# A change to a kernel

A Trainium2 kernel in raw Bass. Each change is traced through the code before it is run; then its result is given, and at the end why.

## The inputs

From the reference program:

~~~python
D_MODEL = 1024
BATCH = 1
SEQ = 512
DEPTH = 1
MEM_LEN = 256
A_HEADS = 4
A_QK_DIM = 64
A_V_DIM = 2 * A_QK_DIM
B_HEADS = 4
B_HEAD_DIM = 64
DILATED_PATTERNS = ((128, 1), (512, 4), (2048, 16))
DILATED_BLK = 128
C_HEADS = 4
C_HEAD_DIM = 64
IDX_HEADS = 8
IDX_DIM = 64
TOPK_MAX = 256
IN_SPLITS = (
    A_HEADS * 2 * A_QK_DIM,
    A_HEADS * 2 * A_QK_DIM,
    A_HEADS * A_V_DIM,
    B_HEADS * B_HEAD_DIM,
    B_HEADS * B_HEAD_DIM,
    B_HEADS * B_HEAD_DIM,
    C_HEADS * C_HEAD_DIM,
    C_HEADS * C_HEAD_DIM,
    C_HEADS * C_HEAD_DIM,
    IDX_HEADS * IDX_DIM,
    IDX_DIM,
    IDX_HEADS,
)
N_IN = 3656
MIX_WIDTH = A_HEADS * A_V_DIM + B_HEADS * B_HEAD_DIM + C_HEADS * C_HEAD_DIM
REL_BUCKETS = 32
REL_MAX_DIST = 2048
N_BIAS_HEADS = A_HEADS + B_HEADS + C_HEADS
MEM_HEADS = 4
MEM_HEAD_DIM = D_MODEL // MEM_HEADS
D_FF = 2816
CONV_WIDTH = 3
Q_BLK = 128
EPS = 1e-6
NEG = -1e30
DEPTH_2 = 2
RMS_EPS = 1e-6
MACARON_WEIGHT = 0.5
N_ODD = DEPTH_2 // 2
def setup_inputs(seed=0):
    out = dict(first_inputs(seed))
    for name, value in second_inputs(seed + 1).items():
        if name != "x":
            out[name + "_2"] = value
    return out
def setup_inputs(seed=0):
    import zlib
    import numpy as np
    out = dict(_drawn_inputs(seed))
    spreads = {}
    factors = {'lam_q1': 8.0,
     'norm_mem': 3.576,
     'pool_scale_2': 3.64,
     'mla_q_norm_g_2': 8.0,
     'mla_kv_norm_g_2': 8.0}
    for name, (base, spread) in spreads.items():
        noise = np.random.default_rng([zlib.crc32(name.encode()), seed]).standard_normal(out[name].shape)
        drawn = base * np.exp(spread * noise) if base else spread * noise
        out[name] = __import__('jax').numpy.asarray(drawn.astype(out[name].dtype))
    for name, factor in factors.items():
        out[name] = (out[name] * factor).astype(out[name].dtype)
    return out
~~~

## The kernel

This version passes the check below. Parts that the changes do not touch are left out, as marked.

~~~python
import math
from contextlib import ExitStack
import numpy as np
import concourse.bass as bass
from concourse import mybir
F32 = mybir.dt.float32
F32R = mybir.dt.float32r
ALU = mybir.AluOpType
ACT = mybir.ActivationFunctionType
AX_X = mybir.AxisListType.X
P = 128
D = 1024
DC = D // P
# ... lines 14 to 40 left out
AHEAD = 3
GROUPS, FIRST_TILE, DOWN_PACK, GROUP_AT = (6, 8, 8), (16, 0, 8), (2, 0, 1), (0, 6, 14)
SEVENS = ("ffn1", "ffn2", "ffn3")
FOLDS = (5, 6, 8)
CHUNK_BASE = [8 * _s + 12 * sum(_f < _s for _f in FOLDS) for _s in range(10)]
SLOTS, PACK_BASE, PAIRED, PAIR_BASE = 0, {}, {}, {}
_paired = _pairs = 0
for _name, _n in STREAM:
    _stage, _, _part = _name.rpartition("_")
    if _stage not in SEVENS:
        PACK_BASE[_name], PAIRED[_name] = SLOTS, _paired
# ... lines 52 to 64 left out
PRODUCTS = (
# ... lines 66 to 68 left out
BY_WEIGHT = (0, 3, 5, 6)
# ... lines 70 to 77 left out
OUT_BASE, _o = {}, 0
for _name, _n in OUTPUTS:
    OUT_BASE[_name] = _o
# ... lines 81 to 119 left out
def fourth(n, first, things=4):
# ... lines 121 to 129 left out
def value(i, step, const):
    return const if i is None else i * step + const
# ... lines 132 to 154 left out
def build_program(nc, A, out):
# ... lines 156 to 173 left out
    whi = put("whi", [P, 4, 8 * P], F32R)
    wlo = put("wlo", [P, 4, 8 * P], F32R)
# ... lines 176 to 185 left out
    small = put("small", [P, 96])
# ... lines 187 to 193 left out
    eps2_c = small[:, 66:67]
    last_norm = small[:, 94:96]
# ... lines 196 to 201 stand in the diff
    negmax = small[:, 68:74]
    expsum = small[:, 74:80]
    invsum = small[:, 80:86]
    idx_w = small[:, 24:56]
    top8 = small[:, 56:64]
    time_rows = small[:, 24:32]
    neg_times = small[:, 88:92]
    angle_rows, angles = small[:, 8:16], small[:, 16:20]
    angle_sq, angle_a, angle_b = small[:, 20:22], small[:, 22:24], small[:, 86:88]
# ... lines 211 to 369 left out
    rope = nc.alloc_sbuf_tensor_at("rope", [P, 2, T], F32, offset=tail_at)
# ... lines 371 to 373 left out
    ffn_hi = put("ffn_hi", [P, 8, T], F32R)
    raw_pair.append(put("raw_pair_odd", [P, 8, T]))
    ffn_lo = put("ffn_lo", [P, 8, T], F32R)
# ... lines 377 to 389 left out
    SUM_BANKS, FOLD_STAT = (6, 7), 5
    ps = ctx.enter_context(nc.psum_tensor("ps", [P, 8, T], F32))
    last_spread = [ps[:, bank, 0:T // 2] for bank in (4, 0)]
    STAT = 7
# ... lines 394 to 399 left out
    low_split = sem("low_split")
    packs_used = sem("packs_used")
    outs_done = sem("outs_done")
# ... lines 403 to 413 left out
    root_ready = sem("root_ready")
# ... lines 415 to 421 left out
    sums_made = sem("sums_made")
# ... lines 423 to 425 left out
    product_made = sem("product_made")
# ... lines 427 to 429 left out
    terms_copied = sem("terms_copied")
# ... lines 431 to 433 left out
    hidden_low = sem("hidden_low")
# ... lines 435 to 520 left out
    lat_arrived = sem("lat_arrived")
# ... lines 522 to 568 left out
        for side in range(2):
# ... lines 570 to 577 left out
    def _(sp):
# ... lines 579 to 597 left out
        def load_waves():
            sp.wait_ge(outs_done, OUT_BASE["pool_hyena"])
            for wave, name in ((cos_even, "dcos"), (sin_even, "dsin")):
                sp.dma_start(wave[:, :, :], A[name][:, 0:2, :]).then_inc(waves_arrived, 16)
            for wave, name in ((cos_i, "dcos"), (sin_i, "dsin")):
                for half in range(2):
                    src = A[name].rearrange("(r o) (f h) s -> o h r f s", o=2, h=2)[1][half][:, :, 0:256]
                    sp.dma_start(wave[64 * half:64 * (half + 1), :, 0, :], src).then_inc(inverse_waves_arrived, 16)
# ... lines 606 to 611 left out
        for n in range(2, mixed + 8):
            if n == behind(IK) + 3:
                sp.wait_ge(outs_done, behind(IK))
                sp.dma_start(proj[64:P, KEYS_AGAIN, :], proj[0:64, IK, :]).then_inc(keys_copied, 16)
# ... lines 616 to 623 left out
        def load_plain(n, wait, at):
            sp.wait_ge(low_split, wait)
            sp.dma_start(raw[:, n % 2, :], A["packs"][at]).then_inc(raw_arrived[n % 2], 16)
        def load_pair(name, g, p, i, wait):
            for part, to in enumerate((slice(1, 3), slice(0, 4, 3))):
# ... lines 629 to 631 left out
                if part == 0:
                    sp.wait_ge(low_split, wait)
                sp.dma_start(raw_pair[p % 2][:, to, :], src).then_inc(pair_arrived[p % 2], 16)
        def seven(name, after, last_order):
            for g, pairs in enumerate(GROUPS):
                base, down = PACK_BASE[f"{name}_up{g}"], PACK_BASE[f"{name}_down{g}"]
                with sp.Fori(0, pairs // 2 - 1) as i:
# ... lines 639 to 641 left out
                for d in range(DC):
                    load_plain(down + d, base if d < 2 else down + d - 1, DRAM_BASE[f"{name}_down"] + 3 * order[d] + DOWN_PACK[g])
                    if d == 1 and (g < 2 or after):
                        for p in range(2):
                            load_pair(name if g < 2 else after, g + 1 if g < 2 else 0, p, None, base + 4 * (pairs - 1 + p))
        for j in range(DC):
            load_plain(hyena + 16 + j, hyena + 15 + j, DRAM_BASE["pool_hyena_out"] + BY_PAIRS[j])
# ... lines 649 to 654 stand in the diff
            load_plain(n, n - 1, DRAM_BASE["mla_down"] + MLA_ORDER[n - mla])
        def load_heads(n, packs, columns):
            sp.wait_ge(low_split, n - 1)
            at = DRAM_BASE["mla_heads"]
            sp.dma_start(raw[:, n % 2, :].rearrange("p (s c) -> p s c", s=len(packs)),
                         A["packs"][at + packs[0]:at + packs[-1] + 1, :, columns].rearrange("s p c -> p s c")
# ... lines 661 to 670 left out
        sp.wait_ge(outs_done, OUT_BASE["mla_out"] + 1)
# ... lines 672 to 674 left out
        for half in range(2):
            cut = half_times(half)
            for d in range((DC, LATE)[half]):
                sp.wait_ge(renormed, DC * half + d + 1)
                sp.dma_start(out[:, d, cut], x[:, d, cut]).then_inc(stored, 16)
        sp.wait_ge(stored, 16 * 2 * DC)
    @block.gpsimd
    def _(pool):
        def split_low(n, i):
            pool.wait_ge(high_split, value(i, 4, n + 1))
            pool.tensor_tensor(wlo[:, n % 4, :], raw[:, n % 2, :], whi[:, n % 4, :].bitcast(F32),
                               ALU.subtract).then_inc(low_split, 1)
# ... lines 687 to 692 left out
        def split_pairs(first, pairs):
            with pool.Fori(0, pairs // 2) as i:
                for p in range(2):
                    for slot in range(4):
                        width = slot_width(slot)
                        pool.wait_ge(high_split, value(i, 8, first + 4 * p + slot + 1))
                        pool.tensor_tensor(wlo[:, slot, 0:width], slot_source(p, slot), whi[:, slot, 0:width].bitcast(F32),
                                           ALU.subtract).then_inc(low_split, 1)
# ... lines 701 to 723 left out
        cut = half_times(1)
# ... lines 725 to 727 left out
    def _(pe):
        def wait_bank(phase, i, step, j):
            n = OUT_BASE[phase] + j - 3
            if i is not None or n > 0:
                pe.wait_ge(outs_done, value(i, step, n))
        def pack(phase, i, per_body, j, target, rhs, chunk0=0, chunks=8, total=8, ready=None, order=None, inside=None):
# ... lines 734 to 736 left out
            for at, b in enumerate(order or range(chunks)):
# ... lines 738 to 740 left out
                wh = whi[:, j % 4, b * P:(b + 1) * P]
                wl = wlo[:, j % 4, b * P:(b + 1) * P]
# ... lines 743 to 748 left out
        def stats(s, bank=STAT):
            pe.wait_ge(squares_summed, 8 * (s + 1))
            if s:
                pe.wait_ge(root_ready, s)
            if s == 3:
                pe.wait_ge(both_sums, 1)
                pe.matmul(ps[:, 6, :], ones[:, :], sumsq[:, :], start=True, stop=True).then_inc(norm_sums, 1)
            source = gained_sq if s == 3 else sumsq
            pe.matmul(ps[:, bank, :], ones[:, :], source[:, :], start=True, stop=True).then_inc(stats_ready, 1)
        def project(phase, outputs, rhs, ready, s=None, n=T):
# ... lines 759 to 768 left out
        def project_out(phase, rhs, ready, packs_each=1, total=8, order=None, taken=None):
            with pe.Fori(0, 2) as i:
                for j in range(4):
# ... lines 772 to 774 left out
                    for c in range(packs_each):
                        pack(phase, i, 4 * packs_each, packs_each * j + c, ps[:, j, :], rhs, chunk0=8 * c,
                             chunks=min(8, total - 8 * c), total=total, ready=ready if j == 0 else None, order=order)
        def attend(A_, scores, turn_blocks, product, extra=None):
# ... lines 779 to 794 left out
        for _ in range(WARM_UPS):
            pe.matmul(ps[:, STAT, 0:P], ones[:, :], ones[:, :], start=True, stop=True)
        for step in range(DC + LAG):
            for n in range(FIRST):
# ... lines 799 to 801 left out
                wh, wl = [w[:, n, k * P:(k + 1) * P] for w in (whi, wlo)]
# ... lines 803 to 934 left out
        def memory_pack(p):
# ... lines 936 to 942 left out
            for k in range(DC):
                wh, wl = [w[:, p % 4, k * P:(k + 1) * P] for w in (whi, wlo)]
# ... lines 945 to 1059 left out
        for t in range(QT):
            if t + 1 < QT:
                filters(t + 1)
            for k, c in enumerate(FILT_ORDER):
                pe.wait_ge(filt_squared, 4 * t + k + 1)
                pe.matmul(ps[:, 4 + c // 2, :], ones[:, :], filt_sq[t % 2][:, c * T:(c + 1) * T],
                          start=(t == 0 and c % 2 == 0), stop=(t == QT - 1 and c % 2 == 1),
                          skip_group_check=True).then_inc(squares_taken, 1)
# ... lines 1068 to 1113 left out
        def inverse(o, h, tiles=(0, 1)):
            bank = 6 - 4 * h
            for ft in tiles:
                pe.wait_ge(y_ready, 4 * o + 2 * h + ft + 1)
                for part, wave in enumerate((cos_i, sin_i)):
                    first, last = ft == 0 and part == 0, ft == 1 and part == 1
# ... lines 1120 to 1139 left out
        pe.wait_ge(outs_done, OUT_BASE["pool_hyena_out"])
# ... lines 1141 to 1159 left out
        def begin_out(j):
            pe.wait_ge(low_split, PACK_BASE["pool_hyena_out"] + j + 1)
            pe.wait_ge(even_mixed, 8)
            for k in range(4):
                pe.wait_ge(out_high, 16 + k + 1)
                for w in (whi, wlo):
                    pe.matmul(ps[:, j, :], w[:, j, k * P:(k + 1) * P], o4_hi[:, k, :], start=(k == 0 and w is whi), stop=False,
                              skip_group_check=True)
        def end_outs():
# ... lines 1169 to 1172 left out
            for k in range(4, DC):
                for j in range(2):
                    pe.wait_ge(out_ready, 8 + k + 1)
                    wh, wl = [w[:, j, k * P:(k + 1) * P] for w in (whi, wlo)]
                    pe.matmul(ps[:, j, :], wh, o4_hi[:, k, :], start=False, stop=False, skip_group_check=True)
                    pe.matmul(ps[:, j, :], wh, o4_lo[:, k, :], start=False, stop=False, skip_group_check=True)
                    mm = pe.matmul(ps[:, j, :], wl, o4_hi[:, k, :], start=False, stop=(k == DC - 1), skip_group_check=True)
                    if k == DC - 1:
                        mm.then_inc(packs_used, 1)
        begin_out(0)
        begin_out(1)
        inverse(1, 1, (1,))
        end_outs()
# ... lines 1186 to 1192 stand in the diff
                slot, half, bank, fold, begins = PRODUCTS[k]
                for c in steps:
                    if s is not None:
                        pe.wait_ge(chunk_ready, CHUNK_BASE[s] + 5 * c + (1, 3, 3, 2, 5, 4, 4)[fold])
                    at = half * T + c * P
                    wh, wl = whi[:, slot, at:at + P], wlo[:, slot, at:at + P]
                    target = ps[:, banks[bank], 0:T // 2]
                    pe.matmul(target, wh, folds[c][:, fold, 0, :], start=begins and c == 0, stop=False, skip_group_check=True)
                    pe.matmul(target, wh, folds[c][:, fold, 1, :], start=False, stop=False, skip_group_check=True)
                    mm = pe.matmul(target, wl, folds[c][:, fold, 0, :], start=False, stop=c == 3, skip_group_check=True)
                return mm
            def weights_and_bank(k):
                if k in BY_WEIGHT and k != 5:
                    pe.wait_ge(low_split, value(i, 8, n + PRODUCTS[k][0] + 1))
                if k in (1, 2):
                    pe.wait_ge(sum_low, value(i, 4, 2 * pair + k))
                if k == 4:
                    pe.wait_ge(low_split, value(i, 8, n + 3))
                if outs is not None and PRODUCTS[k][4]:
# ... lines 1212 to 1232 stand in the diff
            return {"ffn1": 2, "ffn2": 3, "ffn3": 4}[name] * FC + GROUP_AT[g]
# ... lines 1234 to 1253 stand in the diff
            pack(phase, None, 4, j, ps[:, j % 4, :], (ffn_hi, ffn_lo), chunks=GROUPS[g], total=GROUPS[g])
        def seven_down(name, g):
            down_pair(name, g)
            for j in range(2, DC):
# ... lines 1258 to 1268 stand in the diff
                seven_up(name, g, s, before)
                seven_down(name, g)
# ... lines 1271 to 1286 left out
        pe.wait_ge(outs_done, OUT_BASE["mla_out"])
        def three(target, weights, act, first=True, last=True, used=False):
            (wh, wl), (hi, lo) = weights, act
            mm = pe.matmul(target, wh, hi, start=first, stop=False)
            if used:
                mm.then_inc(packs_used, 1)
            pe.matmul(target, wh, lo, start=False, stop=False)
            return pe.matmul(target, wl, hi, start=False, stop=last)
        def latent(c, cut=slice(0, T)):
# ... lines 1296 to 1301 left out
        pe.wait_ge(low_split, heads + 1)
# ... lines 1303 to 1306 left out
        pe.wait_ge(low_split, heads + 2)
        for n in range(8, 16):
# ... lines 1309 to 1311 left out
            wh, wl = [w[:, 1, half * T:(half + 1) * T] for w in (whi, wlo)]
            mm = pe.matmul(target, hi, wh, start=True, stop=False)
            if n == 8:
                mm.then_inc(packs_used, 1)
# ... lines 1316 to 1344 left out
        def latent_scores(s):
            g, cut = s // 4, slice(s % 4 * P, (s % 4 + 1) * P)
# ... lines 1347 to 1409 left out
        LAST = DC - 1
# ... lines 1411 to 1413 left out
        def last_sums(half):
            cut, target = half_times(half), ps[:, STAT, 0:T // 2]
# ... lines 1416 to 1431 left out
        for half in range(2):
            cut, target = half_times(half), ps[:, (3, 5)[half], 0:T // 2]
            for k in range(GROUPS[2]):
                wh, wl = [w[:, LAST % 4, k * P:(k + 1) * P] for w in (whi, wlo)]
# ... lines 1436 to 1446 left out
    def _(act):
# ... lines 1448 to 1470 left out
        def root(s, bank=STAT):
            act.wait_ge(stats_ready, s + 1)
            act.activation(rstd[:, :], ps[:, bank, :], ACT.Sqrt, scale=1.0 / D,
                           bias=eps2_c if s == 3 else eps_c).then_inc(root_ready, 1)
            if s == 3:
                act.wait_ge(norm_sums, 1)
                act.activation(scratch[:, 0, :], ps[:, 6, :], ACT.Sqrt, scale=1.0 / D, bias=eps_c).then_inc(norm_rooted, 1)
# ... lines 1478 to 1487 left out
        def residual(phase, s, packs_each=1):
            base = PACK_BASE[phase] + AHEAD
            with act.Fori(0, 2) as i:
                for j in range(4):
                    for c in range(packs_each):
                        split_high(base + packs_each * j + c, i, 4 * packs_each)
                    chunk(s, j, i, (outs_done, OUT_BASE[phase]))
        def split_direct(name, g, p, slot, i=None):
            n, pair = PACK_BASE[f"{name}_up{g}"] + 4 * p + slot, PAIR_BASE[f"{name}_up{g}"] + p
            if slot == 0:
                act.wait_ge(pair_arrived[p % 2], value(i, 32, 32 * (pair // 2 + 1)))
            if slot == 2:
                act.wait_ge(sums_made, value(i, 8, 4 * pair + 4))
            act.wait_ge(packs_used, value(i, 8, n - 3))
# ... lines 1502 to 1526 stand in the diff
            act.activation(gained[:, side, :], x[:, d, :], ACT.Copy, scale=cols[:, at:at + 1]).then_inc(gain_applied, 1)
            act.wait_ge(gain_applied, 8 * (s - 1) + j + 1)
            if side == 0:
                act.activation(folds[c][:, 0, 0, :], gained[:, 0, FIRST_HALF], ACT.Copy).then_inc(chunk_high, 1)
                act.wait_ge(fold_made, made + 1)
# ... lines 1532 to 1537 stand in the diff
                act.activation(folds[c][:, 4, 0, :], gated[:, LAST_HALF], ACT.Copy).then_inc(chunk_high, 1)
            square(s, j)
        def residual_to_pairs(phase, s, name):
            base = PACK_BASE[phase] + AHEAD
# ... lines 1542 to 1552 stand in the diff
                if d < DC - AHEAD:
                    split_high(base + d)
                act.wait_ge(outs_done, outs + d + 1)
# ... lines 1556 to 1559 left out
            act.wait_ge(squares_summed, 8 * s + last - 1)
            for half in range(2):
                cut = half_times(half)
                act.wait_ge(outs_done, outs + last + half + 1)
                act.activation(squares[:, last % 2, cut], x[:, last, cut], ACT.Square).then_inc(squares_ready, 1)
                act.wait_ge(squares_ready, 8 * s + last + half + 1)
                act.activation(x[:, last, cut], x[:, last, cut], ACT.Copy, scale=col("final_norm_g", last))
                act.wait_ge(stats_ready, s + half + 1)
                if half == 0:
                    act.activation(rstd[:, cut], ps[:, STAT, 0:T // 2], ACT.Sqrt, scale=1.0 / D, bias=eps_c).then_inc(root_ready, 1)
                else:
                    act.activation(last_norm, ps[:, 6, 0:2], ACT.Sqrt, scale=1.0 / D, bias=eps_c).then_inc(root_ready, 1)
            act.wait_ge(stats_ready, 13)
            act.activation(rstd[:, cut], last_spread[1], ACT.Copy).then_inc(root_ready, 1)
            for d in range(LATE, DC):
                act.wait_ge(last_parts, 2 + d - LATE + 1)
                act.dma_start(out[:, d, cut], x[:, d, cut]).then_inc(stored, 16)
# ... lines 1577 to 1581 left out
        def load_filter():
            act.wait_ge(hidden_low, 2 * FC)
            for o in range(2):
                act.dma_start(hy_wout[64 * o:64 * o + 64, :], A["fw_out"][:, 2 * o * T:2 * (o + 1) * T]).then_inc(wout_arrived, 16)
        def feed_forward(n, name, s, conv=False, layer=None):
            base, outs = PACK_BASE[name + "_up"] + AHEAD, OUT_BASE[name + "_up"]
            def up_step(i, g, first=False):
# ... lines 1589 to 1595 left out
                if conv:
                    for side in range(2):
                        act.wait_ge(outs_done, value(i, 4, outs + 2 * g + 1 + side))
# ... lines 1599 to 1606 left out
                else:
                    act.wait_ge(outs_done, value(i, 4, outs + 2 * g + 1))
                    g_buf, h_buf = gate[:, g, :], hidden[:, g, :]
                act.activation(g_buf, g_buf, ACT.Silu).then_inc(gate_ready, 1)
# ... lines 1611 to 1626 left out
        def copy_term(name, g, p, i, k):
            pair, n = PAIR_BASE[f"{name}_up{g}"] + p, PACK_BASE[f"{name}_up{g}"] + 4 * p
            if k == 0:
                act.wait_ge(packs_used, value(i, 8, n + 1))
            else:
                act.wait_ge(product_made, value(i, 6, 3 * pair + k))
            bank = 3 * (p % 2) + (0, 2, 0, 0)[k]
            target = ps[:, bank, LAST_HALF] if k == 1 else terms[p % 2][:, k, :]
            act.activation(target, ps[:, bank, FIRST_HALF], ACT.Copy).then_inc(terms_copied, 1)
        def silu(name, g, p, i, n):
            act.wait_ge(quarter_steps, value(i, 10, 5 * (PAIR_BASE[f"{name}_up{g}"] + p) + 3))
            act.activation(gated[:, :], gated[:, :], ACT.Silu).then_inc(gate_ready, 1)
        def hidden_split(name, g, p, i, n):
            act.wait_ge(hidden_ready, value(i, 2, n * FC + GROUP_AT[g] + p + 1))
            act.activation(ffn_hi[:, bass.ds(value(i, 2, p), 1), :].rearrange("p a t -> p (a t)"), ps[:, 3 * (p % 2), :],
                           ACT.Copy).then_inc(hidden_high, 1)
        def seven_window(name, g, p, i, n, s=None, next_packs=None):
            def ahead(slot):
                if next_packs is None:
                    split_direct(name, g, p + 1, slot, i)
                else:
                    split_high(next_packs + slot)
# ... lines 1649 to 1655 stand in the diff
            copy_term(name, g, p, i, 1)
# ... lines 1657 to 1670 stand in the diff
            seven_window(name, g, 0, None, n, s=s if g == 0 else None)
            with act.Fori(0, pairs // 2 - 1) as i:
                for p in (1, 2):
                    seven_window(name, g, p, i, n)
            seven_window(name, g, pairs - 1, None, n, next_packs=down)
            silu(name, g, pairs - 1, None, n)
            hidden_split(name, g, pairs - 1, None, n)
        def seven(n, name, s, after):
            for g in range(3):
                down = PACK_BASE[f"{name}_down{g}"]
                seven_up(name, g, n, s)
                if g == 2 and after is None:
                    last_residual(f"{name}_down2", s + 1)
                    return
# ... lines 1685 to 1700 stand in the diff
        act.dma_start(ident[:, :], A["ident"]).then_inc(rel_arrived, 16)
        act.wait_ge(setup_steps, 1)
        act.dma_start(maskrow[::APART, :], A["maskrow"]).then_inc(mixer_consts, 16)
        act.dma_start(diagmask[:, :], A["diagmask"]).then_inc(mixer_consts, 16)
        act.dma_start(lamrows[:, :, :], A["lam"].rearrange("(o a) b -> o a b", o=1).broadcast_to([P, 4, 64])).then_inc(mixer_consts, 16)
# ... lines 1706 to 1866 left out
        def attend(A_, exps, store_to, outs, extra=None):
# ... lines 1868 to 1923 left out
        def decay(t, c):
            cut = slice(c * T, (c + 1) * T)
# ... lines 1926 to 1930 left out
        for t in range(QT):
            for k, c in enumerate(FILT_ORDER):
# ... lines 1933 to 1937 left out
                cut = slice(c * T, (c + 1) * T)
# ... lines 1939 to 1960 left out
        base, outs = PACK_BASE["pool_hyena"] + AHEAD, OUT_BASE["pool_hyena"]
        n = 0
        for j in range(16):
# ... lines 1964 to 1966 left out
            if j == 1:
                act.wait_ge(spec_ready, 1)
                act.dma_start(poolw[:, :, :], A["pool_w"]).then_inc(poolw_arrived, 16)
                act.dma_start(pool_count[:, :, :], A["pool_count"].rearrange("(o a) b -> o a b", o=1).broadcast_to([P, 4, T])).then_inc(pool_count_arrived, 16)
            part, c = j // 4, j % 4
            if part != 2:
                at = HY_ORDER[j] - 4
                act.wait_ge(outs_done, outs + j + 1)
# ... lines 1975 to 1982 left out
        def copy_odd(o, h):
            for ft in range(2):
                step = 4 * o + 2 * h + ft
                act.wait_ge(fwd_made, 2 * step + 1)
                if step >= 2:
                    act.wait_ge(even_mixed, step - 1)
# ... lines 1989 to 2004 left out
            act.activation(o4_hi[:, g, :], pooled[:, g, :], ACT.Copy).then_inc(out_high, 1)
        for k in range(4):
# ... lines 2007 to 2015 stand in the diff
        def latent_square(j):
            k = MLA_ORDER[j]
            act.wait_ge(outs_done, outs + j + 1)
            act.activation(scratch[:, k, :], cq[:, k, :], ACT.Square).then_inc(lat_squares, 1)
        def latent_root(k):
            act.wait_ge(norm_sums, 3 - k)
            order(act.activation(cq_root[:, k, :], ps[:, 5 - k, :], ACT.Ln, scale=1.0 / (256, 128)[k], bias=eps_c))
# ... lines 2023 to 2026 left out
        def split_queries(n):
            act.wait_ge(raw_arrived[n % 2], 16 * (plain_before(n) // 2 + 1))
            act.wait_ge(packs_used, n - 3)
# ... lines 2030 to 2032 left out
            act.activation(to(whi), source, ACT.Copy).then_inc(high_split, 1)
# ... lines 2034 to 2101 left out
    def _(dve):
# ... lines 2103 to 2119 left out
        def norm(s):
            dve.wait_ge(root_ready, s + 1)
# ... lines 2122 to 2125 left out
        def residual(phase, s, packs_each=1, factor=1.0):
            base, outs = PACK_BASE[phase], OUT_BASE[phase]
            with dve.Fori(0, 2) as i:
                order.loop(i, 4 if s == 3 else 0)
                for j in range(4):
                    row = bass.ds(value(i, 4, j), 1)
                    dve.wait_ge(packs_used, value(i, 4 * packs_each, base + packs_each * (j + 1)))
# ... lines 2133 to 2135 left out
                    chunk(s, j, i, (outs_done, outs))
            order.end(2)
        def pair_sum(name, g, p, i, k):
            pair = PAIR_BASE[f"{name}_up{g}"] + p
            block, banks = [raw_pair[p % 2][:, n, :] for n in range(6)], [ps[:, bank, :] for bank in SUM_BANKS]
            out, in0, in1, op = (
                (banks[0], block[0], block[3], ALU.add), (block[4], block[1], block[0], ALU.subtract),
                (banks[1], banks[0], block[1], ALU.subtract), (block[5], block[2], banks[1], ALU.subtract),
# ... lines 2144 to 2166 stand in the diff
            source = (gained[:, 0, FIRST_HALF], gated[:, FIRST_HALF], gained[:, 1, :], upped[:, :], gated[:, LAST_HALF])[k]
            dve.tensor_tensor(folds[c][:, where, 1, :], source.rearrange("p (u t) -> p u t", t=T // 2),
                              folds[c][:, where, 0, :].bitcast(F32), ALU.subtract).then_inc(chunk_ready, 1)
        def fold(s, j):
            c, side = j // 2, j % 2
            dve.wait_ge(gain_applied, 8 * (s - 1) + j + 1)
            b11, b12, b21, b22 = [gained[:, r, half] for r in range(2) for half in (FIRST_HALF, LAST_HALF)]
            t1, t2, t3, t4 = gated[:, FIRST_HALF], upped[:, FIRST_HALF], gated[:, LAST_HALF], upped[:, LAST_HALF]
            if side == 0:
                dve.tensor_tensor(t1, b12, b11, ALU.subtract).then_inc(fold_made, 1)
                fold_low_part(s, c, 0)
                fold_low_part(s, c, 1)
            else:
                order(dve.tensor_tensor(t2, b22, t1, ALU.subtract))
                dve.tensor_tensor(t4, b21, t2, ALU.subtract).then_inc(fold_made, 1)
                dve.tensor_tensor(t3, b22, b12, ALU.subtract).then_inc(fold_made, 1)
                for k in range(2, 5):
                    fold_low_part(s, c, k)
            dve.wait_ge(squares_ready, 8 * s + j + 1)
            dve.wait_ge(squares_summed, 8 * s + j)
            dve.tensor_tensor(sumsq[:, :], sumsq[:, :], squares[:, j % 2, :], ALU.add).then_inc(squares_summed, 1)
        def take(phase, j, d, factor):
            dve.wait_ge(packs_used, PACK_BASE[phase] + j + 1)
            dve.scalar_tensor_tensor(out=x[:, d, :], in0=ps[:, j % 4, :], scalar=factor, in1=x[:, d, :], op0=ALU.mult,
                                     op1=ALU.add).then_inc(outs_done, 1)
            dve.wait_ge(outs_done, OUT_BASE[phase] + j + 1)
        def residual_to_pairs(phase, s, factor, name):
# ... lines 2194 to 2200 stand in the diff
            m1, u2, u3 = [terms[p % 2][:, t, :] for t in (0, 2, 3)]
            m5 = ps[:, b + 2, LAST_HALF]
            if k == 0:
                dve.wait_ge(packs_used, value(i, 8, n + 2))
                dve.wait_ge(terms_copied, value(i, 8, 4 * pair + 1))
                ins = dve.tensor_tensor(gates[:, FIRST_HALF], gates[:, FIRST_HALF], m1, ALU.add)
            elif k == 1:
                dve.wait_ge(packs_used, value(i, 8, n + 3))
                dve.wait_ge(terms_copied, value(i, 8, 4 * pair + 3))
                ins = dve.tensor_tensor(gates[:, LAST_HALF], ps[:, b + 2, FIRST_HALF], u2, ALU.add)
            elif k == 2:
                dve.wait_ge(quarter_steps, value(i, 10, 5 * pair + 2))
                ins = dve.tensor_tensor(gated[:, :], gates, rstd[:, :], ALU.mult)
            elif k == 3:
                dve.wait_ge(packs_used, value(i, 8, n + 4))
                dve.wait_ge(terms_copied, value(i, 8, 4 * pair + 4))
                ins = dve.tensor_tensor(both[:, LAST_HALF], m5, u3, ALU.add)
            else:
                dve.wait_ge(quarter_steps, value(i, 10, 5 * pair + 4))
# ... lines 2220 to 2224 left out
            dve.tensor_tensor(ps[:, 3 * (p % 2), :], gated[:, :], ps[:, 3 * (p % 2), :], ALU.mult).then_inc(hidden_ready, 1)
        def low_hidden(name, g, p, i, n):
            dve.wait_ge(hidden_high, value(i, 2, n * FC + GROUP_AT[g] + p + 1))
# ... lines 2228 to 2234 stand in the diff
            if more:
# ... lines 2236 to 2241 stand in the diff
                pair_sum(name, g, p + 1, i, 2)
                sum_low_part(name, g, p + 1, i, 0)
            quarter(name, g, p, i, 0)
            if p:
                low_hidden(name, g, p - 1, i, n)
            if more:
                pair_sum(name, g, p + 1, i, 3)
                sum_low_part(name, g, p + 1, i, 1)
            if s is not None:
                norm(s)
            quarter(name, g, p, i, 1)
            quarter(name, g, p, i, 2)
        def seven(n, name, s, after):
            for g, pairs in enumerate(GROUPS):
                seven_window(name, g, 0, None, n, s=s if g == 0 else None)
                with dve.Fori(0, pairs // 2 - 1) as i:
# ... lines 2258 to 2264 stand in the diff
                low_hidden(name, g, last, None, n)
                phase = f"{name}_down{g}"
                if g == 2 and after is None:
                    last_residual(phase, s + 1, factor=0.5)
                elif g == 2 and after not in SEVENS:
                    residual(phase, s + 1, factor=0.5)
                elif g == 2:
                    residual_to_pairs(phase, s + 1, 0.5, after)
# ... lines 2273 to 2279 stand in the diff
                dve.wait_ge(packs_used, base + packs_each * (d + 1))
                dve.scalar_tensor_tensor(out=x[:, d, :], in0=ps[:, d % 4, :], scalar=factor, in1=x[:, d, :], op0=ALU.mult,
# ... lines 2282 to 2285 left out
            for half in range(2):
                cut = half_times(half)
                dve.wait_ge(last_parts, half + 1)
                dve.scalar_tensor_tensor(out=x[:, last, cut], in0=ps[:, (3, 5)[half], 0:T // 2], scalar=factor, in1=x[:, last, cut],
                                         op0=ALU.mult, op1=ALU.add).then_inc(outs_done, 1)
                dve.wait_ge(root_ready, s + half + 1)
                if half == 0:
                    order(dve.reciprocal(rstd[:, cut], rstd[:, cut]))
                    for d in range(DC):
                        dve.tensor_tensor(x[:, d, cut], x[:, d, cut], rstd[:, cut], ALU.mult).then_inc(renormed, 1)
                else:
# ... lines 2297 to 2299 left out
                    ins.then_inc(root_ready, 1)
                    dve.wait_ge(stats_ready, 12)
                    for d in range(LATE):
                        dve.tensor_tensor(x[:, d, cut], x[:, d, cut], last_spread[0], ALU.mult).then_inc(renormed, 1)
# ... lines 2304 to 2325 left out
        def feed_forward(n, name, s, conv=False, factor=0.5, layer=None):
            base, outs = PACK_BASE[name + "_up"], OUT_BASE[name + "_up"]
# ... lines 2328 to 2618 left out
        for t in range(QT):
            for k, c in enumerate(FILT_ORDER):
                cut = slice(c * T, (c + 1) * T)
# ... lines 2622 to 2680 left out
        base, outs = PACK_BASE["pool_hyena"], OUT_BASE["pool_hyena"]
# ... lines 2682 to 2712 left out
        def spectrum_step(o, h, ft):
            step, bank, chans = 4 * o + 2 * h + ft, 4 - 4 * h + 2 * (1 - ft), slice(256 * h, 256 * h + 256)
# ... lines 2715 to 2877 left out
    phase = (f4(2.0 * math.pi) * np.arange(T, dtype=f4) / f4(T))[:, None] * np.linspace(1e-4, 15, 16, dtype=f4)[None, :]
# ... lines 2879 to 2888 left out
def kernel(**inputs):
# ... lines 2890 to 2945 left out
    feeds, A = {}, {}
    for name, a in arrays.items():
        feeds[f"in_{name}"] = np.ascontiguousarray(a)
        A[name] = nc.dram_tensor(f"in_{name}", a.shape, mybir.dt.from_np(a.dtype), kind="ExternalInput").ap()
# ... lines 2950 to 2954 left out
~~~

## The check

Each version is built for the chip and then run in the instruction-level simulator with its race detector on. The run must end, and the outputs must be finite and agree with the reference within bounds. A version can fail by a data race, a semaphore race, a deadlock, NaN or inf, wrong values, a read of memory that it has not written, or a refusal by the build. The simulator fills memory that was never written with NaN and refuses most reads of bytes that still belong to an earlier tile. The race detector takes semaphore waits and drains, with what follows from them, as order. Queue order serves between TensorE's matmuls and transposes, except in the row-tile case below; on another engine it does not order a compute instruction's write after an earlier compute instruction's read, whatever the distance. It also counts as data races, when nothing orders them, two engines on one PSUM bank and 32-partition quadrant, reads included; two matmuls from different row tiles of one tiling mode into one bank and quadrant; and two Pool instructions in which different Q7 cores both read or both write the same 16 partitions, the cores being counted from each operand's start partition. A wait on an engine's compute instruction covers its earlier compute instructions. Most reads of SBUF or PSUM bytes last written under another tensor's name are refused, padding included.

## Change 1, to the kernel above

~~~diff
--- before.py
+++ after.py
@@ -196,6 +196,7 @@
     last_diagonals = scratch[:, 2, 0:2 * P]
     LATE = 6
     exp_early = small[:, 93:94]
+    silu_early = small[:, 92:93]
     eps_c, lam_c, neglam_c = small[:, 0:1], small[:, 1:2], small[:, 2:3]
     lamsum = small[:, 4:6]
     lamexp = small[:, 6:8]
@@ -649,6 +650,9 @@
         sp.wait_ge(outs_done, OUT_BASE["pool_hyena_out"] + 1)
         for p in range(2):
             load_pair("ffn1", 0, p, None, hyena)
+        for side in range(2):
+            for b in range(4):
+                sp.dma_start(rope[32 * b:32 * b + 32, side, :], A["rope"][32 * side:32 * side + 32, :]).then_inc(lat_arrived, 16)
         seven("ffn1", "ffn2", BY_PAIRS)
         seven("ffn2", None, range(DC))
         for n in range(mla, mla + 4):
@@ -1186,7 +1190,7 @@
         for j in range(2, DC):
             wait_bank("pool_hyena_out", None, 4, j)
             pack("pool_hyena_out", None, 4, j, ps[:, j % 4, :], (o4_hi, o4_lo))
-        def seven_pair(name, g, p, i, s=None, outs=None):
+        def seven_pair(name, g, p, i, s=None, outs=None, rooted=None):
             banks = [3 * (p % 2) + k for k in range(3)]
             n, pair = PACK_BASE[f"{name}_up{g}"] + 4 * p, PAIR_BASE[f"{name}_up{g}"] + p
             def product(k, steps):
@@ -1212,21 +1216,27 @@
                     pe.wait_ge(outs_done, outs + 5 + PRODUCTS[k][2])
             if p:
                 pe.wait_ge(hidden_low, value(i, 2, hidden_before(name, g) + p - 1))
+            def counted(k, mm):
+                mm.then_inc(packs_used if k in BY_WEIGHT else product_made, 1)
             if s is not None:
-                for first in range(3):
-                    for early in (0, 1, 3):
-                        if first == 0:
-                            weights_and_bank(early)
-                        product(early, (first,))
-            for k in range(7):
-                early = s is not None and k in (0, 1, 3)
-                if not early:
+                for k in (0, 1):
                     weights_and_bank(k)
+                    counted(k, product(k, range(4)))
+                weights_and_bank(3)
+                product(3, range(3))
+                weights_and_bank(2)
+                pe.wait_ge(terms_copied, 4 * pair + 1)
+                product(2, range(3))
+                for k in (2, 3):
+                    counted(k, product(k, (3,)))
+                stats(s, FOLD_STAT)
+            for k in range(7) if s is None else range(4, 7):
+                weights_and_bank(k)
                 if k in (2, 4, 6):
                     pe.wait_ge(terms_copied, value(i, 8, 4 * pair + (1, 3, 4)[k // 2 - 1]))
-                product(k, (3,) if early else range(4)).then_inc(packs_used if k in BY_WEIGHT else product_made, 1)
-                if k == 4 and s is not None:
-                    stats(s, FOLD_STAT)
+                if k == 1 and rooted is not None:
+                    pe.wait_ge(root_ready, rooted)
+                counted(k, product(k, range(4)))
             if outs is not None:
                 pe.wait_ge(outs_done, outs + 8)
         def hidden_before(name, g):
@@ -1234,20 +1244,19 @@
         def down_pair(name, g):
             phase, chunks = f"{name}_down{g}", GROUPS[g]
             pe.wait_ge(hidden_low, hidden_before(name, g) + chunks - 1)
-            for cut in (range(chunks - 1), (chunks - 1,)):
-                for j in range(2):
-                    if cut[0] == 0:
-                        wait_bank(phase, None, 4, j)
-                        pe.wait_ge(low_split, PACK_BASE[phase] + j + 1)
-                    else:
-                        pe.wait_ge(hidden_low, hidden_before(name, g) + chunks)
-                    for k in cut:
-                        wh, wl = whi[:, j, k * P:(k + 1) * P], wlo[:, j, k * P:(k + 1) * P]
-                        pe.matmul(ps[:, j, :], wh, ffn_hi[:, k, :], start=(k == 0), stop=False, skip_group_check=True)
-                        pe.matmul(ps[:, j, :], wh, ffn_lo[:, k, :], start=False, stop=False, skip_group_check=True)
-                        mm = pe.matmul(ps[:, j, :], wl, ffn_hi[:, k, :], start=False, stop=(k == chunks - 1), skip_group_check=True)
-                    if cut[0]:
-                        mm.then_inc(packs_used, 1)
+            for j, cut in ((0, range(chunks - 1)), (1, range(2)), (0, range(chunks - 1, chunks)), (1, range(2, chunks))):
+                if cut[0] == 0:
+                    wait_bank(phase, None, 4, j)
+                    pe.wait_ge(low_split, PACK_BASE[phase] + j + 1)
+                if cut[-1] == chunks - 1:
+                    pe.wait_ge(hidden_low, hidden_before(name, g) + chunks)
+                for k in cut:
+                    wh, wl = whi[:, j, k * P:(k + 1) * P], wlo[:, j, k * P:(k + 1) * P]
+                    pe.matmul(ps[:, j, :], wh, ffn_hi[:, k, :], start=(k == 0), stop=False, skip_group_check=True)
+                    pe.matmul(ps[:, j, :], wh, ffn_lo[:, k, :], start=False, stop=False, skip_group_check=True)
+                    mm = pe.matmul(ps[:, j, :], wl, ffn_hi[:, k, :], start=False, stop=(k == chunks - 1), skip_group_check=True)
+                if cut[-1] == chunks - 1:
+                    mm.then_inc(packs_used, 1)
         def down_pack(name, g, j):
             phase = f"{name}_down{g}"
             wait_bank(phase, None, 4, j)
@@ -1258,11 +1267,9 @@
                 down_pack(name, g, j)
         def seven_up(name, g, s, before):
             seven_pair(name, g, 0, None, s=s if g == 0 else None, outs=OUT_BASE[before if g == 0 else f"{name}_down{g - 1}"])
-            if g == 0:
-                pe.wait_ge(root_ready, s + 1)
             with pe.Fori(0, GROUPS[g] // 2 - 1) as i:
                 for p in (1, 2):
-                    seven_pair(name, g, p, i)
+                    seven_pair(name, g, p, i, rooted=s + 1 if g == 0 and p == 1 else None)
             seven_pair(name, g, GROUPS[g] - 1, None)
         def seven(name, s, before):
             for g in range(3):
@@ -1502,25 +1509,16 @@
             act.activation(whi[:, slot, 0:slot_width(slot)], slot_source(p % 2, slot), ACT.Copy).then_inc(high_split, 1)
         def split_sum(name, g, p, k, i=None):
             n, pair = PACK_BASE[f"{name}_up{g}"] + 4 * p + k, PAIR_BASE[f"{name}_up{g}"] + p
-            act.wait_ge(sums_made, value(i, 8, 4 * pair + (1, 3)[k]))
+            act.wait_ge(sums_made, value(i, 8, 4 * pair + (1, 3)[k]) if p else 4 * pair + 4)
             if p:
                 act.wait_ge(product_made, value(i, 6, 3 * pair - 2 + k))
             else:
                 act.wait_ge(packs_used, n - 3)
             act.activation(whi[:, k, T:2 * T], ps[:, SUM_BANKS[k], :], ACT.Copy).then_inc(sum_high, 1)
-        def first_pair(name, g, step):
-            if step == 0:
-                split_direct(name, g, 0, 0)
-                split_sum(name, g, 0, 0)
-            elif step == 1:
-                split_sum(name, g, 0, 1)
-                split_direct(name, g, 0, 1)
-            else:
-                split_direct(name, g, 0, 2)
         def square(s, j):
             act.wait_ge(squares_summed, 8 * s + j - 1)
             act.activation(squares[:, j % 2, :], x[:, BY_PAIRS[j], :], ACT.Square).then_inc(squares_ready, 1)
-        def fold(s, j):
+        def fold(s, j, name):
             c, side, d = j // 2, j % 2, BY_PAIRS[j]
             made, at = 12 * FOLDS.index(s) + 3 * c, COLS_OF_SET[s] + d
             act.wait_ge(chunk_ready, CHUNK_BASE[s] + 5 * c)
@@ -1532,6 +1530,8 @@
                 act.activation(folds[c][:, 3, 0, :], gated[:, FIRST_HALF], ACT.Copy).then_inc(chunk_high, 1)
             else:
                 act.activation(folds[c][:, 1:3, 0, :], gained[:, 1, :].rearrange("p (u t) -> p u t", u=2), ACT.Copy).then_inc(chunk_high, 1)
+                if j == DC - 1:
+                    copy_term(name, 0, 0, None, 0)
                 act.wait_ge(fold_made, made + 2)
                 act.activation(folds[c][:, 5:7, 0, :], upped[:, :].rearrange("p (u t) -> p u t", u=2), ACT.Copy).then_inc(chunk_high, 1)
                 act.wait_ge(fold_made, made + 3)
@@ -1542,11 +1542,12 @@
             for j in range(DC):
                 if j < DC - AHEAD:
                     split_high(base + j)
-                elif j < DC - 1:
-                    first_pair(name, 0, j - (DC - AHEAD))
+                else:
+                    split_direct(name, 0, 0, j - (DC - AHEAD))
                 act.wait_ge(outs_done, OUT_BASE[phase] + j + 1)
-                fold(s, j)
-            first_pair(name, 0, 2)
+                fold(s, j, name)
+                if j in (4, 5):
+                    split_sum(name, 0, 0, j - 4)
         def last_residual(phase, s):
             base, outs, last = PACK_BASE[phase] + AHEAD, OUT_BASE[phase], DC - 1
             for d in range(last):
@@ -1649,7 +1650,8 @@
             split_direct(name, g, p, 3, i)
             if p:
                 silu(name, g, p - 1, i, n)
-            copy_term(name, g, p, i, 0)
+            if s is None:
+                copy_term(name, g, p, i, 0)
             if next_packs is not None:
                 act.wait_ge(product_made, 3 * (PAIR_BASE[f"{name}_up{g}"] + p) + 1)
             ahead(0)
@@ -1657,14 +1659,18 @@
             if next_packs is None:
                 split_sum(name, g, p + 1, 0, i)
             copy_term(name, g, p, i, 2)
+            if s is not None:
+                root(s, FOLD_STAT)
+                copy_term(name, g, p, i, 3)
             if p:
                 hidden_split(name, g, p - 1, i, n)
             if next_packs is None:
                 split_sum(name, g, p + 1, 1, i)
             ahead(1)
-            copy_term(name, g, p, i, 3)
-            if s is not None:
-                root(s, FOLD_STAT)
+            if s is None:
+                copy_term(name, g, p, i, 3)
+            else:
+                act.activation(silu_early, eps_c, ACT.Silu)
             ahead(2)
         def seven_up(name, g, n, s):
             pairs, down = GROUPS[g], PACK_BASE[f"{name}_down{g}"]
@@ -1685,16 +1691,16 @@
                 if g == 2 and after not in SEVENS:
                     residual(f"{name}_down2", s + 1)
                     return
+                if g == 2:
+                    residual_to_pairs(f"{name}_down2", s + 1, after)
+                    return
                 for j in range(DC):
                     if j < DC - AHEAD:
                         split_high(down + AHEAD + j)
-                    elif g < 2 or j < DC - 1:
-                        first_pair(name if g < 2 else after, (g + 1) % 3, j - (DC - AHEAD))
-                    if g == 2:
-                        act.wait_ge(outs_done, OUT_BASE[f"{name}_down2"] + j + 1)
-                        fold(s + 1, j)
-                if g == 2:
-                    first_pair(after, 0, 2)
+                    else:
+                        if j < DC - 1:
+                            split_sum(name, g + 1, 0, j - (DC - AHEAD))
+                        split_direct(name, g + 1, 0, j - (DC - AHEAD))
         act.dma_start(cols[:, 0:N_COLS], A["cols"]).then_inc(cols_arrived, 16)
         act.dma_start(onehot[:, :], A["onehot"]).then_inc(rel_arrived, 16)
         act.dma_start(relb[:, :], A["rel_bias"]).then_inc(rel_arrived, 16)
@@ -2007,9 +2013,6 @@
             act.wait_ge(mixed_ready, k + 1)
             act.activation(o4_hi[:, 4 + k, :], o4[:, k % 2, :], ACT.Copy).then_inc(out_high, 1)
         residual_to_pairs("pool_hyena_out", 5, "ffn1")
-        for side in range(2):
-            for b in range(4):
-                act.dma_start(rope[32 * b:32 * b + 32, side, :], A["rope"][32 * side:32 * side + 32, :]).then_inc(lat_arrived, 16)
         seven(2, "ffn1", 5, "ffn2")
         seven(3, "ffn2", 6, "mla_down")
         base, outs, heads = PACK_BASE["mla_down"] + AHEAD, OUT_BASE["mla_down"], PACK_BASE["mla_heads"]
@@ -2144,23 +2147,15 @@
             )[k]
             if k == 0:
                 dve.wait_ge(pair_arrived[p % 2], value(i, 32, 32 * (pair // 2 + 1)))
-            if k >= 2:
+            if k >= 2 and p:
                 dve.wait_ge(sum_high, value(i, 4, 2 * pair + k - 1))
+            elif k >= 2:
+                dve.wait_ge(sums_made, 4 * pair + 2 * k - 3)
             dve.tensor_tensor(out, in0, in1, op).then_inc(sums_made, 1)
         def sum_low_part(name, g, p, i, k):
             dve.wait_ge(sum_high, value(i, 4, 2 * (PAIR_BASE[f"{name}_up{g}"] + p) + k + 1))
             dve.tensor_tensor(wlo[:, k, T:2 * T], ps[:, SUM_BANKS[k], :], whi[:, k, T:2 * T].bitcast(F32),
                               ALU.subtract).then_inc(sum_low, 1)
-        def first_pair(name, g, step):
-            if step == 0:
-                pair_sum(name, g, 0, None, 0)
-                pair_sum(name, g, 0, None, 1)
-            elif step == 1:
-                pair_sum(name, g, 0, None, 2)
-                sum_low_part(name, g, 0, None, 0)
-            elif step == 2:
-                pair_sum(name, g, 0, None, 3)
-                sum_low_part(name, g, 0, None, 1)
         def fold_low_part(s, c, k):
             dve.wait_ge(chunk_high, CHUNK_BASE[s] + 5 * c + k + 1)
             where = (slice(0, 1), slice(3, 4), slice(1, 3), slice(5, 7), slice(4, 5))[k]
@@ -2194,7 +2189,11 @@
             for j in range(DC):
                 take(phase, j, BY_PAIRS[j], factor)
                 fold(s, j)
-                first_pair(name, 0, j - 4)
+                if phase.rpartition("_")[0] not in SEVENS and j in (2, 3):
+                    pair_sum(name, 0, 0, None, 2 * j - 4)
+                    pair_sum(name, 0, 0, None, 2 * j - 3)
+                if j in (4, 5):
+                    sum_low_part(name, 0, 0, None, j - 4)
         def quarter(name, g, p, i, k):
             pair, n, b = PAIR_BASE[f"{name}_up{g}"] + p, PACK_BASE[f"{name}_up{g}"] + 4 * p, 3 * (p % 2)
             both, gates = ps[:, b, :], ps[:, b + 1, :]
@@ -2228,7 +2227,7 @@
             row = bass.ds(value(i, 2, p), 1)
             dve.tensor_tensor(ffn_lo[:, row, :].rearrange("p a t -> p (a t)"), ps[:, 3 * (p % 2), :],
                               ffn_hi[:, row, :].rearrange("p a t -> p (a t)").bitcast(F32), ALU.subtract).then_inc(hidden_low, 1)
-        def seven_window(name, g, p, i, n, more=True, s=None):
+        def seven_window(name, g, p, i, n, more=True, s=None, following=None):
             if p:
                 quarter(name, g, p - 1, i, 3)
                 quarter(name, g, p - 1, i, 4)
@@ -2236,6 +2235,9 @@
                 pair_sum(name, g, p + 1, i, 0)
             if p:
                 make_hidden(name, g, p - 1, i, n)
+            if following is not None:
+                for k in range(4):
+                    pair_sum(*following, 0, None, k)
             if more:
                 pair_sum(name, g, p + 1, i, 1)
             if more:
@@ -2258,7 +2260,8 @@
                     for p in (1, 2):
                         seven_window(name, g, p, i, n)
                 last = pairs - 1
-                seven_window(name, g, last, None, n, more=False)
+                seven_window(name, g, last, None, n, more=False,
+                             following=(name, g + 1) if g < 2 else (after, 0) if after in SEVENS else None)
                 quarter(name, g, last, None, 3)
                 quarter(name, g, last, None, 4)
                 make_hidden(name, g, last, None, n)
@@ -2273,7 +2276,8 @@
                 else:
                     for j in range(DC):
                         take(phase, j, j, 0.5)
-                        first_pair(name, g + 1, j - 4)
+                        if j in (4, 5):
+                            sum_low_part(name, g + 1, 0, None, j - 4)
         def last_residual(phase, s, factor, packs_each=1):
             base, last = PACK_BASE[phase], DC - 1
             for d in range(last):
~~~

### Trace

1. The hunks in order.
   - `silu_early` names `small[:, 92:93]`.
   - The eight `rope` DMAs (`lat_arrived`) move from ACT to SP.
   - `seven_pair` on PE reorders the first pair: products 0 and 1, most of 3 and 2, then `stats` in bank 5. The `root_ready` wait moves into pair 1 (`rooted`).
   - `down_pair` interleaves banks 0 and 1 differently.
   - ACT `split_sum` waits for all four sums when p is 0; `first_pair` is gone. `copy_term(..., 0)` moves into `fold` at j = 7. `root` precedes term 3, and a dummy Silu is added.
   - DVE `pair_sum` and `sum_low_part` of pair 0 move. The sums go into the last window (`following`), or into j = 2, 3 after a phase outside SEVENS.

2. Is column 92 free? `neg_times` is 88:92, `exp_early` is 93:94 and `last_norm` is 94:96. Among the printed names nothing owns 92. Nothing reads it, and its source `eps_c` is already written. Activation from SBUF to SBUF is legal.

3. PE, first pair. `weights_and_bank(0)` waits for `low_split` n+1 and, if product 0 begins its bank, for `outs_done` outs+5+bank. `product(0, range(4))` needs its chunk 3 operand. `copy_term` 0 yields `m1`, which goes with the b11 fold. That asks for `chunk_ready` base+15+1, made by DVE at j = 6. `packs_used` then becomes n+1.

4. Can ACT hang in `fold` at j = 7? `copy_term` 0 waits for `packs_used >= n+1`, which step 3 gives without anything ACT does later in that fold. Even a fold 1 or 2 operand (+3) would need only the `chunk_high` issued just before the copy. Slot 0 was split at j = 5, so Pool's low half can arrive. The `PRODUCTS` rows are left out, but the term names and bank numbers support this reading. No cycle appears.

5. PE continues. Product 2 waits for `sum_low` 2·pair+2 and `terms_copied` 4·pair+1, the latter from that copy. Its chunk 3 needs later fold parts, which DVE makes once ACT goes on. Counts leave as before: `packs_used` for product 0, `product_made` for 1 and 2, `packs_used` for 3. `stats` needs `squares_summed` 8(s+1), finished at DVE j = 7, where ACT's square waits only on completed work. Product 4 waits for `terms_copied` 4·pair+3, and ACT makes copies 1 and 2 before it. Between copy 2 and copy 3, `root` waits for `stats_ready`, issued before product 4. This also closes.

6. PSUM collisions. The Trainium skill's PSUM page says that two engines on one bank and quadrant collide, reads included. Copy 0 reads bank 0 while PE is in banks 2 and 1, and product 2 into bank 0 waits for it. Copy 1 works in bank 2, and copy 2 reads bank 0 after product 2 ended. Product 4 waits for both.

7. Does pair 1 hit bank 5 while ACT takes the root? Its banks are 3, 4 and 5. Copy terms 0 and 1 place product 0 in bank 3 and product 1 in bank 5. `if k == 1 and rooted is not None: pe.wait_ge(root_ready, rooted)` stands before product 1 with the old value s+1. The Fori repeats a satisfied wait.

8. Pair 0's sums. DVE k = 2 now waits for `sums_made` 4·pair+1 and k = 3 for 4·pair+3, exactly the sums they read. Removing the `sum_high` wait could let ACT read bank 6 while DVE does. `split_sum` for p = 0 now waits for 4·pair+4, so ACT starts after all four, and `sum_low_part` still waits for each `sum_high`.

9. `following` in the last window, GROUPS 6: last p = 5, next pair uses `raw_pair[0]`. Blocks 4 and 5 there fed pair 4's splits. `make_hidden` of pair 4 comes first on DVE, after quarters that waited for PE's use of those packs, hence for Pool's and ACT's reads. Banks 6 and 7 were last read by `sum_low_part` of pair 5 in the previous window; ACT's reads were awaited through `sum_high`, and DVE's own are covered by the later `quarter_steps` waits. The load needs `low_split` base+4·5, reached by pair 4, so `pair_arrived` does not depend on this window. For g = 2, `(after, 0)` matches SP's load; `mla_down` gives None.

10. Down phases, g < 2. DVE at j = 4 waits for `sum_high`. ACT at its j = 5 runs `split_sum` 0, needing `packs_used` next−3, which is five packs. At j = 6, sum 1 needs six. PE's packs 4 and 5 need only `outs_done` outs+1 and outs+2, and high splits ACT made earlier. Pack 4 occupied slot 0 and pack 5 slot 1, so the overwrites are released. In `residual_to_pairs` the sums are split after folds 4 and 5, with the same thresholds.

11. After `pool_hyena_out`, sums at j = 2 and 3 need the pairs that SP loads after outs+1, which `take` j = 0 gives. Banks 6 and 7 served the inverse transforms; `end_outs` had waited for every mixed output, and pack 2 follows it. `mla_out` starts with whole packs in banks 0 to 3. `terms[0]` is written only after product 0, so after every output pack.

12. `down_pair` for 6 chunks: bank 0 gets 0..4, bank 1 gets 0..1, bank 0 gets 5 after `hidden_low` full, bank 1 gets 2..5. Starts, stops and two increments match the old ones, in the same j order.

13. `rope` on SP. The old place followed ACT's wait for outs+8; the new one follows outs+1 and the `low_split` wait. Does a buffer at `tail_at` still feed packs 2..7? The allocation lines and the `lat_arrived` waits are left out. `raw_pair_odd` is loaded at the same moment, which does not prove retired memory at `tail_at`. The eight increments of 16 are unchanged.

14. Dummy Silu and early `root`: `rstd`'s readers from the previous stage finished before `squares_summed`, and `norm` still waits for `root_ready` s+1.

15. No printed line fails. The riskiest new access is the earlier `rope` load, closed only as far as SP's `outs_done` wait. Next is `copy_term` 0 inside `fold`, closed by `packs_used` n+1 from product 0. The forecast is a pass, with the remaining doubt on a data race in `rope`'s memory.

Verdict before the run: it passes the check (chance of passing: 72 in 100).

### Result

The version passed the check. It also gave the right result on a Trainium2 chip.

## Why change 1 passed

A near version failed with a data race:

~~~text
RaceCondition: Single-core race (core 0)
READ(ps) without proper synchronization with prior op WRITE(ps) which is DVE instruction #1258, but this READ is only synchronized with DVE instructions through #1253.
Prior Instruction I-20251 : DVE TensorTensor out=[dt.float32@ps_set+3584:[[4096, 128], [1, 512]]] in=[dt.float32@ps_set+3072:[[4096, 128], [1, 512]], dt.float32@raw_pair_even_164_set+512:[[4096, 128], [1, 512]]] op=AluOpType.subtract  update:S[sums_made]++1
[cut]
~~~

From that version to this one:

~~~diff
--- before.py
+++ after.py
@@ -2150,4 +2150,6 @@
             if k >= 2 and p:
                 dve.wait_ge(sum_high, value(i, 4, 2 * pair + k - 1))
+            elif k >= 2:
+                dve.wait_ge(sums_made, 4 * pair + 2 * k - 3)
             dve.tensor_tensor(out, in0, in1, op).then_inc(sums_made, 1)
         def sum_low_part(name, g, p, i, k):
~~~

The change drops the `sum_high` waits from pair 0's sums. The easiest place to break is inside DVE itself: the sum with `k` 2 reads `banks[0]`, written by `k` 0, and the sum with `k` 3 reads `banks[1]`, written by `k` 2. In `dve.wait_ge(sums_made, 4 * pair + 2 * k - 3)` the thresholds are 4·pair+1 and 4·pair+3, exactly the counts after sums 0 and 2.

The near version lacked that `elif`. Its message gives the prior write as DVE #1258: output at `ps` offset 3584, which is 7·512, bank 7; input at 3072, bank 6; and block 1 of the even pair buffer. That is `pair_sum` with `k` 2. The read was ordered only through #1253. The message does not name the reader; it is likely the next sum, `block[2]` minus `banks[1]`. Sum 2 was likely spared at the first call site because `take` at `j` 3 waits on `outs_done` after sum 0.

The deciding rule comes from the message and the check: a DVE instruction reading an earlier DVE result needs a wait or an explicit drain. The Trainium skill's page "VectorE: DVE Perf Modes" agrees that the DRAIN does not make a same-engine read-after-write safe. The near version on a chip: not run.

ACT's reads of banks 6 and 7 are kept apart by its wait for `4 * pair + 4`.

The trace in hindsight. The forecast was right. Step 8 decided it: both thresholds, 4·pair+1 and 4·pair+3, recount correctly, and it names them as the sums read. Step 11 is incomplete: "which `take` j = 0 gives" omits that the pair loads queue behind the last plain load, which waits for `low_split` hyena+22, so for output pack 5. ACT splits that pack at `j` 2 before its `fold`, so no cycle forms. Steps 3, 4, 6 and 7 inferred product operands or banks, because the `PRODUCTS` rows are left out; step 9's slot sources, step 13's `rope` memory and step 14's earlier `rstd` readers also rested on unprinted lines. The pass settles the `rope` doubt for the simulator; the chip run shows a right result.

To carry over. When a change removes a cross-engine wait from a chain of VectorE operations, check whether that wait also ordered one VectorE result before the next VectorE read of it, and count that the replacement threshold includes the producer's own increment.
